# A change to a kernel

A Trainium2 kernel in raw Bass. Each change is traced through the code before it is run; then its result is given, and at the end why.

## The inputs

From the reference program:

~~~python
D_MODEL = 1024
BATCH = 1
SEQ = 256
DEPTH = 2
N_MIXERS = 2
N_CONV_LAYERS = (DEPTH + 1) // 2
N_ATTN_LAYERS = DEPTH // 2
D_FF = 2816
CONV_WIDTH = 3
HEAD_DIM = 64
N_HEADS = D_MODEL // HEAD_DIM
DILATION_GROUPS = ((128, 1), (512, 4), (2048, 16))
N_GROUPS = len(DILATION_GROUPS)
BLOCK = 128
N_BUCKETS = 32
MAX_EXACT = N_BUCKETS // 2
MAX_DISTANCE = 2048
RMS_EPS = 1e-6
NEG_INF = -1e30
DEPTH_2 = 1
RET_HEADS = 4
RET_DK = 128
RET_DV = D_MODEL // RET_HEADS
GDN_HEADS = 4
GDN_DK = 128
GDN_DV = D_MODEL // GDN_HEADS
CHUNK = 64
CONV_K = 4
N_GROUPS_2 = 4
EXPERTS_PER_GROUP = 4
TOP_K = 2
D_FF_EXPERT = 512
ROPE_BASE = 10000.0
NORM_EPS = 1e-6
L2_EPS = 1e-6
N_MOD = 6
RET_QK = RET_HEADS * RET_DK
RET_V = RET_HEADS * RET_DV
GDN_QK = GDN_HEADS * GDN_DK
GDN_V = GDN_HEADS * GDN_DV
IN_WIDTHS = (RET_QK, RET_QK, RET_V, RET_V, GDN_QK, GDN_QK, GDN_V, GDN_V, GDN_HEADS, GDN_HEADS, D_MODEL, D_MODEL)
D_IN = sum(IN_WIDTHS)
F32 = jnp.float32
_drawn_inputs = setup_inputs
def setup_inputs(seed=0):
    out = dict(first_inputs(seed))
    for name, value in second_inputs(seed + 1).items():
        if name != "x":
            out[name + "_2"] = value
    return out
def setup_inputs(seed=0):
    import zlib
    import numpy as np
    out = dict(_drawn_inputs(seed))
    spreads = {}
    factors = {'attn_q_gain': 7.848,
     'attn_k_gain': 7.566,
     'mod_b_2': 4.138,
     'norm_mix_w_2': 8.0,
     'gdn_a_log_2': 4.455,
     'gdn_dt_bias_2': 3.543,
     'gdn_norm_w_2': 8.0,
     'norm_ffn_w_2': 8.0,
     'b_group_2': 8.0,
     'b_router_2': 33.427}
    for name, (base, spread) in spreads.items():
        noise = np.random.default_rng([zlib.crc32(name.encode()), seed]).standard_normal(out[name].shape)
        drawn = base * np.exp(spread * noise) if base else spread * noise
        out[name] = jnp.asarray(drawn.astype(out[name].dtype))
    for name, factor in factors.items():
        out[name] = (out[name] * factor).astype(out[name].dtype)
    return out
~~~

## The kernel

This version passes the check below. Parts that the changes do not touch are left out, as marked.

~~~python
from contextlib import ExitStack
import numpy as np
import concourse.bass as bass
from concourse import mybir
F32 = mybir.dt.float32
F32R = mybir.dt.float32r
U32 = mybir.dt.uint32
ALU = mybir.AluOpType
ACT = mybir.ActivationFunctionType
AX_X = mybir.AxisListType.X
P = 128
T = 256
TT = T // P
D = 1024
KT = D // P
# ... lines 16 to 18 left out
EXPERTS, D_EXP = 16, 512
N_MOE = EXPERTS * D_EXP // STEP_F
# ... lines 21 to 28 left out
EPS = 1e-6
NEG = -1e30
UNIT = 2048
STAGE, GATE_ROW_AT = 94576, 86384
RAW = 6
SPLIT = 4
SCRATCH = 8192
U_FFN = 3 * N_FFN
U_CONV, U_ATT, U_MIX, U_OUT = 12, 36, 32, 4
U0 = {}
_at = 0
for _name, _n in (("ffn0", U_FFN), ("conv", U_CONV), ("conv_out", U_OUT), ("ffn1", U_FFN), ("ffn2", U_FFN),
                  ("att", U_ATT), ("att_out", U_OUT), ("ffn3", U_FFN), ("mix", U_MIX), ("mix_out", U_OUT),
                  ("moe", 3 * N_MOE)):
    U0[_name] = _at
    _at += _n
COL = {}
_at = 0
for _name, _n in (("ffn1", 16), ("mix", 16), ("ffn2", 16), ("conv", 24), ("nmix2", 8), ("nffn2", 8), ("c", 8),
                  ("qgain", 3), ("kgain", 3)):
    COL[_name] = _at
    _at += _n
ROWS_A = _at
for _name, _n in (("modb", 48), ("taps", 64)):
    COL[_name] = _at
    _at += _n
ROWS_B = _at - ROWS_A
N_COLS = _at
RQ, RK, RV, RG, GQKV, GZ, GA, GATE_A, GATE_B = 0, 512, 1024, 2048, 3072, 5120, 6144, 6152, 7176
D_IN = 8200
CHUNKS = (("rq", RQ), ("rk", RK), ("rv0", RV), ("rv1", RV + 512),
          ("gz0", GZ), ("gz1", GZ + 512), ("gb0", GATE_B), ("gb1", GATE_B + 512),
          ("rg0", RG), ("rg1", RG + 512), ("ga0", GATE_A), ("ga1", GATE_A + 512))
MOD_PAIR = {0: (0, 1), 1: (3, 4), 3: (2, 5)}
BRIDGE_START, BRIDGE_TABLES, BRIDGE_TURN, BRIDGE_ATT, BRIDGE_HIDDEN = 8, 4, 6, 12, 6
LEVELS = 7
# ... lines 65 to 70 stand in the diff
        ORDER = {
            "start_pool": (("eps_set", 1), ("ones_set", 1), ("zero_set", 1), ("gd_pad", 2), ("gx_zeroed", 2), ("back_ready", 2)),
            "start_scalar": (("first_hi", 1), ("second_hi", 1), ("cs_ready", 1)),
            "start_vector": (("first_lo", 1), ("second_lo", 1), ("bias_masked", 1)),
            "mix_scalar": (("wab_hi", 1), ("gab_sb", 1), ("gd_abs", 1), ("gd_exp", 2), ("gd_beta", 1), ("gd_tok0", 2), ("gd_sq", 2), ("gd_rms", 1), ("gd_egc", 2),
                           ("gd_decay", 2), ("gd_qkT", 4), ("gd_vtok0", 2), ("gd_at_copy", 2), ("ret_qkT", 4), ("gd_w_copy", 1),
                           ("gd_u_copy0", 2), ("gd_s_copy", 2), ("ret_ss0", 4), ("go_ss0", 4), ("ret_rms0", 1), ("go_rms0", 1),
                           ("ret_ss1", 4), ("go_ss1", 4), ("ret_rms1", 1), ("go_rms1", 1)),
            "mix_vector": (("wab_lo", 1), ("gd_x", 2), ("gd_tok1", 2), ("gd_small", 17), ("gd_ldb", 1), ("gd_ss", 2), ("gd_rstd", 2), ("gd_l2", 2),
                           ("gd_gc_copy", 2), ("gd_gld", 1), ("gd_rel", 8), ("gd_mask", 2), ("gd_a", 8), ("gd_off0", 2), ("gd_vtok1", 2),
                           ("gd_off1", 2), ("gd_u_copy1", 2), ("ret_dec0", 4), ("ret_dec1", 4), ("gd_vnew", 2), ("ret_rstd0", 1),
                           ("ret_y0", 4), ("go_rstd0", 1), ("go_y0", 4), ("ret_rstd1", 1), ("ret_y1", 4), ("go_rstd1", 1), ("go_y1", 4)),
            "mix_tensor": (("gab_T", 1), ("gab_mm", 1), ("gd_turned", 2), ("gd_gc", 1), ("gd_gb", 2), ("gd_qk_turned", 1), ("gd_vt0", 1), ("gd_kk", 2), ("gd_qk", 2),
                           ("gd_vt1", 1), ("gd_at", 2), ("ret_turned", 2), ("gd_w", 1), ("ret_score0", 2), ("gd_u", 2), ("ret_score1", 2),
                           ("gd_s", 1), ("gd_out0", 1), ("ret_out0", 1), ("gd_ws", 1), ("gd_out1", 1), ("ret_out1", 1)),
            "landed_a": (("bias_tile0", 256), ("gathered0", 64)),
            "landed_b": (("bias_tile1", 256), ("gathered1", 64)),
            "landed_c": (("wab_in", 16), ("gathered2", 64)),
            "landed_d": (("mirror_in", 16), ("gathered3", 48)),
            "landed_e": (("bias_in", 48), ("table_put", 64)),
            "landed_f": (("x_loaded0", 16),),
            "landed_g": (("x_loaded1", 16), ("table_rest", 96)),
            "landed_h": (("first_loaded", 32), ("rows_put", 32)),
            "moe_vector": (("rw_lo", 1), ("rt_gx", 1), ("rt_sx", 1), ("chosen", 2), ("order_ready", 1), ("rank_read", 1), ("slot_ready", 1), ("info_ready", 1),
# ... lines 95 to 101 stand in the diff
            done = 0
            for name, n in steps:
                AT[name], COUNTER[name] = done, counter
                done += n
        def S(name):
            name = COUNTER.get(name, name)
            if name not in sems:
                sems[name] = ctx.enter_context(nc.semaphore(name))
            return sems[name]
        def sb(name, shape, dt=F32, scope=ctx):
            return scope.enter_context(nc.sbuf_tensor(name, shape, dt))
        hi = [sb(f"hi{i}", [P, UNIT], F32R) for i in range(SPLIT)]
        raw, lo = [], []
        def unit_slot(i):
            with ExitStack() as sc:
                raw.append(sb(f"raw{i}", [P, UNIT], F32, sc))
            lo.append(sb(f"lo{i}", [P, UNIT], F32R))
        for i in range(RAW // 2):
            unit_slot(i)
        xT = sb("xT", [P, KT, 2, T], F32R)
        xT_hi, xT_lo = xT[:, :, 0, :], xT[:, :, 1, :]
        with ExitStack() as sc:
            w16 = sb("w16", [P, 2 * TT * D], F32, sc)
        with ExitStack() as sc:
            e_in = [sb(f"e_in{i}", [P, 4, 2 * P], F32R, sc) for i in range(4)]
        sb("w16_home", [P, 2 * TT * D])
        xn = w16[:, 0:TT * D].rearrange("p (t d) -> p t d", t=TT)
        val = w16[:, TT * D:2 * TT * D].rearrange("p (k t) -> p k t", k=KT)
        ps = ctx.enter_context(nc.psum_tensor("ps", [P, 8, 512], F32))
        GU = [(0, 1), (2, 3)]
        ACC = [4, 5, 6, 7]
        moe_rows = nc.dram_tensor("expert_rows", (2 * T, D), F32, kind="Internal")
        x_rows = nc.dram_tensor("token_rows", (T, D), F32, kind="Internal")
        slot_table = nc.dram_tensor("slot_table", (MOE_ROWS * P, 4), F32, kind="Internal")
        bias_vec = nc.dram_tensor("bias_by_distance", (ATT_G * HEADS, DIST), F32, kind="Internal")
        def ffn_memory(sc, tag):
# ... lines 138 to 235 left out
        with ExitStack() as sc:
# ... lines 237 to 252 left out
            halves = sb("halves", [P, 2, 512], F32, sc)
# ... lines 254 to 262 left out
            elog2 = sb("elog", [P, TT, EXPERTS], F32, sc)
            epick = sb("epick", [P, TT, GROUPS, EPG], F32, sc)
            choice = sb("choice", [P, TT, EPG], F32, sc)
            by_expert = sb("by_expert", [P, TT, 3, EXPERTS], F32, sc)
# ... lines 267 to 269 left out
            slot_at = sb("slot_at", [P, EXPERTS], F32, sc)
            before = sb("before", [P, TT, EXPERTS], F32, sc)
# ... lines 272 to 279 left out
        for i in range(RAW // 2, RAW):
# ... lines 281 to 296 left out
        def load_unit(sp, u, halves):
            if u >= RAW:
                sp.wait_ge(S("pair_used"), u - RAW + 1)
            for dst, src in halves:
                sp.dma_start(dst, src).then_inc(S(f"raw_loaded{u % RAW}"), 16)
        def load_tokens(sp, t):
            sp.dma_start(h[:, t, :], a["x"].rearrange("o (t p) d -> t p (o d)", p=P)[t]).then_inc(S(f"x_loaded{t}"), 16)
        def load_first_unit(sp, halves):
            for half, sem in zip(halves, ("first_loaded", "raw_loaded0")):
# ... lines 306 to 318 left out
        def round_unit(act, u):
            if ("a", u) in done:
                return
            act.wait_ge(S(f"raw_loaded{u % RAW}"), 32 * (u // RAW + 1))
            if u >= SPLIT:
                act.wait_ge(S("pair_used"), u - SPLIT + 1)
            nc.scalar.activation(hi[u % SPLIT][:, :], raw[u % RAW][:, :], ACT.Copy).then_inc(S("hi_ready"), 1)
        def split_unit(dve, u):
# ... lines 327 to 329 left out
            nc.vector.tensor_tensor(lo[u % RAW][:, :], raw[u % RAW][:, :], hi[u % SPLIT][:, :].bitcast(F32),
                                    ALU.subtract).then_inc(S("lo_ready"), 1)
        HALF = slice(0, UNIT // 2), slice(UNIT // 2, UNIT)
        def round_first_unit(act, half):
            act.wait_ge(S("raw_loaded0" if half else "first_loaded"), 32)
            nc.scalar.activation(hi[0][:, HALF[half]], raw[0][:, HALF[half]], ACT.Copy).then_inc(S("hi_ready" if half else "first_hi"), 1)
            done.add(("a", 0))
        def split_first_unit(dve, half):
            dve.wait_ge(S("hi_ready" if half else "first_hi"), 1 + (0 if half else AT["first_hi"]))
            nc.vector.tensor_tensor(lo[0][:, HALF[half]], raw[0][:, HALF[half]], hi[0][:, HALF[half]].bitcast(F32),
                                    ALU.subtract).then_inc(S("lo_ready" if half else "first_lo"), 1)
            done.add(("s", 0))
        def round_second_unit(act):
            act.wait_ge(S("raw_loaded1"), 32)
            for half in range(2):
                nc.scalar.activation(hi[1][:, HALF[half]], raw[1][:, HALF[half]], ACT.Copy).then_inc(S("hi_ready" if half else "second_hi"), 1)
            done.add(("a", 1))
        def split_second_unit(dve):
            for half in range(2):
                dve.wait_ge(S("hi_ready" if half else "second_hi"), 2 if half else AT["second_hi"] + 1)
                nc.vector.tensor_tensor(lo[1][:, HALF[half]], raw[1][:, HALF[half]], hi[1][:, HALF[half]].bitcast(F32),
# ... lines 351 to 354 left out
        def wait_used(eng, u):
            eng.wait_ge(S("pair_used"), u + 1)
# ... lines 357 to 359 left out
        def product(dst, w_hi, w_lo, x_hi, x_lo, start, stop):
            nc.tensor.matmul(dst, w_hi, x_hi, start=start, stop=False, skip_group_check=True)
            nc.tensor.matmul(dst, w_hi, x_lo, start=False, stop=False, skip_group_check=True)
            return nc.tensor.matmul(dst, w_lo, x_hi, start=False, stop=stop, skip_group_check=True)
        def unit_parts(u):
            return hi[u % SPLIT][:, :], lo[u % RAW][:, :]
        def out_products(u, o_hi, o_lo, k0, first, last, order, beside=lambda: None):
            w_hi, w_lo = (x.rearrange("p (k n) -> p k n", k=2) for x in unit_parts(u))
            for k, t in order:
                for n in range(2):
                    ts, ns = slice(t * P, t * P + P), slice(n * 512, n * 512 + 512)
                    last_mm = product(ps[:, ACC[2 * t + n], :], o_hi[:, k0 + k, ts], o_lo[:, k0 + k, ts],
                                      w_hi[:, k, ns], w_lo[:, k, ns], first and k == 0, last and k == 1)
                    beside()
            return last_mm
        def out_unit(pe, u, o_hi, o_lo, k0, first):
            pe_wait_unit(pe, u)
            out_products(u, o_hi, o_lo, k0, first, False,
                         [(k, t) for k in range(2) for t in range(TT)]).then_inc(S("pair_used"), 1)
        def out_pair(pe, u, parts, turn_first, turn_last=False, beside=lambda: None):
# ... lines 380 to 385 left out
            out_products(u, o_hi, o_lo, k0, False, False, [(0, 1), (1, 1)]).then_inc(S("pair_used"), 1)
# ... lines 387 to 390 left out
            out_products(u + 1, o_hi, o_lo, k0, False, True, [(1, 1)]).then_inc(S("pair_used"), 1)
# ... lines 392 to 395 left out
        def tok_products(u, half, bank, t, ready=lambda k: None, pick=every_second):
            w_hi, w_lo = (x.rearrange("p (k n) -> p k n", k=4) for x in unit_parts(u))
            for k in range(4):
                kk = 4 * half + k
                ready(kk)
                last = product(ps[:, bank, :], pick(xT_hi, kk, t), pick(xT_lo, kk, t), w_hi[:, k, :], w_lo[:, k, :], kk == 0, kk == KT - 1)
            return last
        def tok_unit(pe, u, half, banks):
# ... lines 404 to 406 left out
            last.then_inc(S("pair_used"), 1)
        def early_units(pe, u, n, turn_second, wait_half=None, bank_free=lambda: None, between=lambda: None, turn_at=(1, 5)):
            order = [(t, i) for t in range(TT) for i in range(2)] if wait_half is None else [(t, i) for i in range(2) for t in range(TT)]
            for t, i in order:
# ... lines 411 to 416 left out
                w_hi, w_lo = (x.rearrange("p (k n) -> p k n", k=KT) for x in unit_parts(u + i))
                ts = slice(t * P, t * P + P)
                for k in range(KT):
# ... lines 420 to 425 left out
                    last = product(ps[:, 2 * t + i, 0:T], xT_hi[:, k, ts], xT_lo[:, k, ts], w_hi[:, k, :], w_lo[:, k, :],
                                   k == 0, k == KT - 1)
                last.then_inc(S("pair_used" if t else "early"), 1)
# ... lines 429 to 447 left out
        def feat_unit(pe, u, bank):
            pe_wait_unit(pe, u)
            w_hi, w_lo = (x.rearrange("p (k n) -> p k n", k=KT) for x in unit_parts(u))
            for k in range(KT):
                for f in range(2):
                    fs = slice(f * P, f * P + P)
                    last = product(ps[:, bank, f * T:f * T + T], w_hi[:, k, fs], w_lo[:, k, fs], xT_hi[:, k, :],
                                   xT_lo[:, k, :], k == 0 and f == 0, k == KT - 1)
            last.then_inc(S("pair_used"), 1)
        def halves_k(u, src, nk):
            dst = raw[u % RAW][:, :].rearrange("p (k n) -> p k n", k=nk)
# ... lines 459 to 466 left out
        def halves_act(act, n, t):
            i = 2 * (n - 1) + t
            for c in range(2):
                act.wait_ge(S("h_ready" if c else "h_half"), i + 1)
                cs_ = slice(c * 512, c * 512 + 512)
# ... lines 472 to 479 left out
        def norm_dve(dve, n, t):
# ... lines 481 to 483 left out
            for c in range(2):
                cs_ = slice(c * 512, c * 512 + 512)
# ... lines 486 to 509 left out
        def turn_act(act, n, t, scale, shift=None):
            ts, q = slice(t * P, t * P + P), turned_together(n)
# ... lines 512 to 520 left out
        def turn_dve(dve, n, t, scale=None):
            ts = slice(t * P, t * P + P)
            if n in BY_VALUE:
                for q in range(4):
                    ks = slice(2 * q, 2 * q + 2)
                    dve.wait_ge(S("turned_val"), TURN_AT["turned_val", n] + 8 * t + 2 * q + 2)
                    nc.vector.tensor_copy(xT_hi[:, ks, ts], val[:, ks, ts]).then_inc(S("xT_hi_ready"), 1)
                    dve.wait_ge(S("xT_hi_ready"), TURN_AT["xT_hi_ready", n] + 4 * t + q + 1)
                    nc.vector.tensor_tensor(xT_lo[:, ks, ts], val[:, ks, ts], xT_hi[:, ks, ts].bitcast(F32),
# ... lines 530 to 546 left out
        def gated_border_dve(dve, n, gated):
            gate, add = gated
            gate(0)
# ... lines 550 to 552 left out
            gate(1)
# ... lines 554 to 603 left out
        def ffn_sp(sp, f, w_in, w_out, mod_src=None, mod_ring=None, mod_n=0):
            ins, outs = w_in.rearrange("(k p) f -> p k f", p=P), w_out.rearrange("(c p) n -> c p n", p=P)
            def load_in(i, ft):
                u = f.ab(i) + ft
                dst = raw[u % RAW][:, :].rearrange("p (k g n) -> p k g n", k=KT, g=2)
# ... lines 609 to 612 left out
                else:
                    load_unit(sp, u, [(dst[:, :, g, :], ins[:, :, g * D_FF + c:g * D_FF + c + P]) for g in range(2)])
            def load_out(j):
                u = f.out(j)
                dst = raw[u % RAW][:, :].rearrange("p (k n) -> p k n", k=2)
                load_unit(sp, u, [(dst[:, k, :], outs[2 * j + k, :, :]) for k in range(2)])
# ... lines 619 to 634 left out
        def piece(t, ft):
            return slice((2 * t + ft) * P, (2 * t + ft) * P + P)
# ... lines 637 to 683 left out
        def ffn_dve(dve, f, mod_ring=None, mod_part=None, mod_acc=None, mod_n=0):
            m, last = f.mem, N_FFN - 1
            def modulation(it, b):
                dve.wait_ge(S(f"mod_loaded{b}"), it * 32 + (mod_n * 128 + 32))
                for k in range(4):
                    kk = 4 * b + k
# ... lines 690 to 694 left out
                    if kk == 0:
                        ins = nc.vector.tensor_scalar(mod_part[:, :], src, cs[:, 0:1], None, ALU.mult)
                    else:
                        dst = mod_part[:, :] if kk < KT - 1 else mod_acc[:, it, :]
                        ins = nc.vector.scalar_tensor_tensor(dst, src, cs[:, kk:kk + 1], mod_part[:, :], ALU.mult, ALU.add)
# ... lines 700 to 713 left out
            def gated(j):
# ... lines 715 to 717 left out
                for ft in range(2):
                    ts = slice(ft * T, ft * T + T)
# ... lines 720 to 753 left out
        def ffn_pe(pe, f, n, turn_second, turn_first, wait_half=None, bank_free=lambda: None, between=lambda: None, beside=lambda: None):
            m = f.mem
            def gate_up(i, ft):
# ... lines 757 to 762 left out
                w_hi, w_lo = (x.rearrange("p (k g n) -> p k g n", k=KT, g=2) for x in unit_parts(u))
                for k in range(KT):
                    for g in range(2):
                        nc.tensor.matmul(ps[:, GU[ft][g], :], w_hi[:, k, g, :], xT[:, k, :, :], start=k == 0, stop=False,
                                         skip_group_check=True)
                        last = nc.tensor.matmul(ps[:, GU[ft][g], 0:T], w_lo[:, k, g, :], xT_hi[:, k, :], start=False,
                                                stop=k == KT - 1, skip_group_check=True)
                last.then_inc(S("pair_used"), 1)
# ... lines 771 to 856 left out
        def add_gated(dve, last_unit, v, tmp, n, banks=ACC):
            def gate(t):
# ... lines 859 to 864 left out
            def add(t):
                for c in range(2):
                    cs_ = slice(c * 512, c * 512 + 512)
                    dve.wait_ge(S("gated"), 4 * n + 2 * t + c + 1)
                    nc.vector.tensor_tensor(h[:, t, cs_], h[:, t, cs_], tmp[:, t, cs_], ALU.add).then_inc(S("h_ready" if c else "h_half"), 1)
            return gate, add
        def out_sp(sp, u0, w):
            src = w.rearrange("(k p) n -> p k n", p=P)
            for m in range(U_OUT):
                load_unit(sp, u0 + m, halves_k(u0 + m, src[:, 2 * m:2 * m + 2, :], 2))
# ... lines 875 to 887 left out
        def conv_sp(sp):
            src = a["conv_w_in"].rearrange("o (k p) n -> p (o k) n", p=P)
            for i in range(4):
                for part in range(3):
                    u = U0["conv"] + 3 * i + part
                    c = part * D + i * 256
                    load_unit(sp, u, halves_k(u, src[:, :, c:c + 256], KT))
# ... lines 895 to 982 left out
        def att_sp(sp):
            src = a["attn_w_qkv"].rearrange("o (k p) n -> p (o k) n", p=P)
            for ch in range(NCH):
                at = (6 * (ch // 6) + CHUNK_OF[ch % 6]) * 512
                for half in range(2):
                    u = U0["att"] + 2 * ch + half
                    load_unit(sp, u, halves_k(u, src[:, 4 * half:4 * half + 4, at:at + 512], 4))
# ... lines 990 to 1013 left out
        def att_pe(pe, n, turn_second, turn_first):
# ... lines 1015 to 1026 left out
            def first_chunk():
                def ready(t, kk):
                    wait_xT(pe, n, t, kk)
                    if (t, kk) == (0, 7):
                        turn_second()
                for t in range(TT):
                    for half in range(2):
                        if t == 0:
                            pe_wait_unit(pe, U0["att"] + half)
                        last = tok_products(U0["att"] + half, half, t, t, lambda kk: ready(t, kk), lambda x, k, t: x[:, k, t * P:t * P + P])
                        if t:
                            last.then_inc(S("pair_used"), 1)
# ... lines 1039 to 1158 left out
        def att_dve(dve, n):
# ... lines 1160 to 1202 left out
            def half_out(hf):
                dve.wait_ge(S("att_value"), 16 * (hf + 1))
                hs = slice(8 * hf, 8 * hf + 8)
# ... lines 1206 to 1244 left out
        def heads(fn):
            for hd in range(RH):
                last = fn(hd, slice(hd * P, hd * P + P))
# ... lines 1248 to 1250 left out
        def mix_sp(sp):
            src = a["w_in"].rearrange("o (k p) n -> p (o k) n", p=P)
            for m in range(8):
                u = U0["mix"] + m
                load_unit(sp, u, halves_k(u, src[:, :, GQKV + m * 256:GQKV + m * 256 + 256], KT))
            for c, (_, col) in enumerate(CHUNKS):
                for half in range(2):
                    u = U0["mix"] + 8 + 2 * c + half
                    load_unit(sp, u, halves_k(u, src[:, 4 * half:4 * half + 4, col:col + 512], 4))
# ... lines 1260 to 1288 left out
        def chunk_half(pe, j, pair):
# ... lines 1290 to 1292 left out
            w_hi = hi[u % SPLIT][:, :].rearrange("p (k n) -> p k n", k=4)
            w_lo = lo[u % RAW][:, :].rearrange("p (k n) -> p k n", k=4)
            for t in range(TT):
                if c and half == pair == 0:
                    pe.wait_ge(S("proj_copy"), 2 * (c - 1) + t + 1)
                ts = slice(t * P, t * P + P)
                for k in range(2 * pair, 2 * pair + 2):
                    kk = 4 * half + k
                    last = product(ps[:, t, :], xT_hi[:, kk, ts], xT_lo[:, kk, ts], w_hi[:, k, :], w_lo[:, k, :],
                                   kk == 0, kk == KT - 1)
                if half == pair == 1 and t == 0:
                    last.then_inc(S("proj_t0"), 1)
            if pair == 1:
                last.then_inc(S("pair_used"), 1)
# ... lines 1307 to 1422 left out
        def gdn_scores_pe(pe):
            pe.wait_ge(S("gd_qkT"), AT["gd_qkT"] + 4)
            for t in range(TT):
                ts = slice(t * P, t * P + P)
                heads(lambda hd, c: nc.tensor.matmul(ps[:, 4 + t, c], gT[:, 1, hd, ts], gT[:, 1, hd, ts], start=True, stop=True,
                                                     skip_group_check=True)).then_inc(S("gd_kk"), 1)
            for t in range(TT):
                ts = slice(t * P, t * P + P)
# ... lines 1431 to 1526 left out
        def ret_out_pe(pe, hp):
# ... lines 1528 to 1532 left out
            for i in range(2):
                hd, c = 2 * hp + i, i * DV
                v = slice(hd * DV, hd * DV + DV)
# ... lines 1536 to 1551 left out
        def mix_proj_act(act):
# ... lines 1553 to 1595 left out
            def post(c):
                kind = CHUNKS[c][0]
                half = int(kind[2]) if len(kind) == 3 else 0
                hs = slice(half * 512, half * 512 + 512)
# ... lines 1600 to 1766 left out
        def mix_proj_dve(dve):
# ... lines 1768 to 1802 left out
            def gate(c):
# ... lines 1804 to 1808 left out
            for p in range(N_HALF):
# ... lines 1810 to 1836 left out
                if p == 16:
                    gate(6)
                if p == 17:
                    gdn_vnew_dve(dve)
                if p == 18:
                    gate(7)
# ... lines 1843 to 1846 left out
                if p == 20:
                    gate(8)
# ... lines 1849 to 1851 left out
                if p == 22:
                    gate(9)
                if p == 23:
                    gate(10)
                    merge(dve, 0)
            merged_lo_dve(dve, 0)
            gate(11)
# ... lines 1859 to 2011 left out
        def ret_norm_dve(dve, hp):
            hs = slice(2 * hp, 2 * hp + 2)
# ... lines 2014 to 2030 left out
        def merge(dve, hf):
            dve.wait_ge(S("sig_used"), 5 + hf)
            dve.wait_ge(S("go_y1"), AT["go_y1"] + 4)
            hs = slice(hf * 512, hf * 512 + 512)
            nc.vector.tensor_tensor(gr[:, :, hs], gr[:, :, hs], gg[:, :, hs], ALU.add).then_inc(S("merged"), 1)
        def merged_lo_dve(dve, hf):
            for b in range(2):
                ks = slice(4 * hf + 2 * b, 4 * hf + 2 * b + 2)
                dve.wait_ge(S("mo_hi"), 2 * hf + b + 1)
                nc.vector.tensor_tensor(xT_lo[:, ks, :], ps[:, 2 + b, :].rearrange("p (k t) -> p k t", k=2),
                                        xT_hi[:, ks, :].bitcast(F32), ALU.subtract).then_inc(S("mo_lo"), 1)
        KINDS = "-DLLDLLdLLSSLSSL"
        N_POS = EXPERTS
        H = P // 2
# ... lines 2045 to 2059 left out
        FIRST_ROUTED = U0["moe"] + 6
# ... lines 2061 to 2064 left out
        BLOCKS, WIDTH, N_BLOCKS = {0: (0, 1)}, {0: P, 1: P}, 2
# ... lines 2066 to 2090 left out
        def parts_of(j):
            return ((0, 4), (4, 8)) if rows_in(j) == P else ((0, 8),)
        XPARTS = []
        for _n in range(1, N_POS):
            _rows = [HOME[b][0] for b in BLOCKS[_n]]
            if _n in HEAVY:
                _rows += [_rows[1] + 1]
                XPARTS += [(_rows[0], 0), (_rows[1], 0)] + [(_rows[2], p) for p in range(2)]
                XPARTS += [(j, 1) for j in _rows[0:2] if len(parts_of(j)) == 2]
            elif _n not in PAIRED and _n not in BETWEEN:
                XPARTS += [(_rows[0], p) for p in range(len(parts_of(_rows[0])))]
        XPART = {jp: q for q, jp in enumerate(XPARTS)}
        LAST_PART = {j: XPART[j, len(parts_of(j)) - 1] for j in range(N_ROWS)}
# ... lines 2104 to 2106 left out
        for _q, (_j, _p) in reversed(list(enumerate(XPARTS))):
            _first = min(GUU[POSITION[b]][2 * _p] for b in ROWS[_j])
            _at = max(min(_at - 2, _first - 4), FIRST_ROUTED - 2)
            X_AFTER[_q] = _at
        _at = FIRST_ROUTED - 3
# ... lines 2112 to 2131 left out
        def gu_bank(b):
            return 2 * GU_PAIR[b]
# ... lines 2134 to 2212 left out
        def moe_pool(pool):
# ... lines 2214 to 2233 left out
                                        None, bounds_check=2 * T - 1, oob_is_err=False).then_inc(S(f"y_stored{i % YS}"), 16)
            pool.wait_ge(S("rows_put"), AT["rows_put"] + 32)
            pool.wait_ge(S("first_rows"), AT["first_rows"] + 1)
            for j in range(3):
                gather(j)
            pool.wait_ge(S("rows_zeroed"), 80)
            pool.wait_ge(S("slot_ready"), AT["slot_ready"] + 1)
            for t in range(TT):
                for c in range(2):
                    pool.indirect_dma_start(slot_table.ap(), bass.IndirectOffsetOnAxis(slot_of[:, 2 * t + c:2 * t + c + 1], 0),
                                            slot_ids[:, t, c, :], None, bounds_check=N_ROWS * P - 1,
                                            oob_is_err=False).then_inc(S("table_put"), 16)
            pool.wait_ge(S("table_rest"), AT["table_rest"] + 16 * TABLE_REST)
            gather(3)
            nc.gpsimd.tensor_scalar(back_kept[:, :], slot_no[:, 0:T], tab[:, HOME[BLOCKS[KEPT][0]][0], 3:4], None,
                                    ALU.is_equal).then_inc(S("back_ready"), 1)
            nc.gpsimd.tensor_scalar(back_last[:, :], slot_no[:, 0:T], tab_last[:, 3:4], None, ALU.is_equal).then_inc(S("back_ready"), 1)
            rows, stored = 4, 0
            for u in range(FIRST_ROUTED, LAST_UNIT + 1):
                while rows < N_ROWS and X_AFTER[LAST_PART[rows - 4]] <= u:
                    gather(rows)
                    rows += 1
                while stored < len(Y_ORDER) and y_due(POSITION[Y_ORDER[stored]]) <= u:
                    scatter(stored, Y_ORDER[stored])
                    stored += 1
            for i in range(stored, len(Y_ORDER)):
                scatter(i, Y_ORDER[i])
        def moe_sp(sp):
            gate, up_ = (a[w].rearrange("o g e (k p) f -> p (o g e) k f", p=P) for w in ("w_gate", "w_up"))
            down_ = a["w_down"].rearrange("o g e (k p) n -> p (o g e) k n", p=P)
            expert = {0: None}
            def pick_expert(src, n, ks):
                if n == 0:
                    return src[:, 0, ks, :]
                return src[:, bass.ds(expert[n], 1), ks, :].rearrange("p e k f -> p (e k) f")
            def load(n, kind, i):
# ... lines 2270 to 2280 stand in the diff
                sp.wait_ge(S("table_put"), AT["table_put"] + 64)
                sp.wait_ge(S("first_rows"), AT["first_rows"] + 3)
                sp.dma_start(tab[:, 3:N_ROWS, :], rows[:, 3:N_ROWS, :]).then_inc(S("table_rest"), 16)
                for i, n in enumerate(BETWEEN):
                    s = SLOT[BLOCKS[n][0]]
                    sp.dma_start(tab_b[0:H, i, :], slot_table.ap()[s:s + H, :]).then_inc(S("table_rest"), 16)
                s = SLOT[BLOCKS[LAST][0]]
                for x in range(2):
                    sp.dma_start(tab_last[x * H:x * H + H, :], slot_table.ap()[s:s + H, :]).then_inc(S("table_rest"), 16)
            for step in SEQUENCE[0:6]:
                load(*step)
            for t in range(TT):
                sp.wait_ge(S("xtok0"), AT[f"xtok{t}"] + 2)
                sp.dma_start(x_rows.ap()[t * P:t * P + P, :], xtok[:, t, :]).then_inc(S("rows_put"), 16)
            sp.wait_ge(S("order_ready"), AT["order_ready"] + 1)
            for i, (n, kind, part) in enumerate(SEQUENCE[6:]):
                if n not in expert:
                    expert[n] = sp.value_load(order[0:1, RANK[n]:RANK[n] + 1], min_val=1, max_val=EXPERTS - 1)
                load(n, kind, part)
                if i == 7:
                    tables()
            for i in range(YS):
                sp.wait_ge(S(f"y_stored{i}"), 16 * len(Y_ORDER[i::YS]))
            sp.wait_ge(S("x_parted"), len(XPARTS))
            for t in range(TT):
                for c in range(2):
                    r = (c * TT + t) * P
                    sp.dma_start(y_back[:, t, c, :], moe_rows.ap()[r:r + P, :]).then_inc(S(f"y_loaded{t}"), 16)
        def router_act(act):
            act.wait_ge(S("router_const"), 80)
            nc.scalar.activation(rw_hi[:, :, :], rw[:, :, :], ACT.Copy).then_inc(S("rw_hi"), 1)
        def moe_act(act):
            u0 = U0["moe"]
            def token_rows(t):
                act.wait_ge(S("x_back0"), AT[f"x_back{t}"] + 1)
                for c in range(2):
                    nc.scalar.activation(xtok[:, t, c * 512:c * 512 + 512], ps[:, 6 + c, :], ACT.Copy).then_inc(S("xtok0"), 1)
            def silu(n):
                for b in BLOCKS[n]:
                    if light(b):
                        continue
                    if n == 0 and b == 0:
                        act.wait_ge(S("dense_up"), AT["dense_up"] + 1)
# ... lines 2324 to 2327 left out
                    nc.scalar.activation(prod[b % 2][:, :], ps[:, gu_bank(b), :], ACT.Silu).then_inc(S("e_silu"), 1)
                    if n == 0:
                        yield
            def lower_half(n):
                for b in BLOCKS[n]:
                    if light(b):
# ... lines 2334 to 2336 left out
                        nc.scalar.activation(halves[0:H, :, :], ps[H:P, gu_bank(b):gu_bank(b) + 2, :], ACT.Copy).then_inc(S("e_lower"), 1)
            def light_silu(n):
                for b in BLOCKS[n]:
                    if light(b):
                        act.wait_ge(S("e_sum"), LIGHTS.index(b) + 1)
                        act.wait_ge(S("e_turned"), b - 1)
                        nc.scalar.activation(prod[b % 2][0:H, :], halves[0:H, 0, :], ACT.Silu).then_inc(S("e_silu"), 1)
# ... lines 2344 to 2361 left out
            def x_hi(q):
# ... lines 2363 to 2365 left out
            def dense_copy(t):
                if t:
                    wait_used(act, DNU[0][1])
                else:
                    act.wait_ge(S("dense_y"), AT["dense_y"] + 1)
                for c in range(2):
                    nc.scalar.activation(dacc[:, t, c * 512:c * 512 + 512], ps[:, y_bank(t) + c, :], ACT.Copy).then_inc(S("dacc"), 1)
            def due(u):
# ... lines 2374 to 2376 left out
                for q in range(len(XPARTS)):
                    if X_AFTER[q] + 4 == u:
                        x_hi(q)
# ... lines 2380 to 2407 left out
            round_unit(act, FIRST_ROUTED)
            next(dense_silu)
            inner_hi(1)
            round_unit(act, FIRST_ROUTED + 1)
            dense_copy(0)
            for u in range(FIRST_ROUTED + 2, LAST_UNIT + 1):
                if u == FIRST_ROUTED + 3:
# ... lines 2415 to 2428 left out
        def moe_dve(dve):
# ... lines 2430 to 2443 left out
            dve.wait_ge(S("rt_mm"), AT["rt_mm"] + 1)
# ... lines 2445 to 2476 left out
            dve.wait_ge(S("rank_mm"), AT["rank_mm"] + 1)
            counts = ps[:, 4, 2 * EXPERTS + 1:3 * EXPERTS]
            then(nc.vector.scalar_tensor_tensor(key[:, :], counts, 16.0, moe_cols[:, 1:EXPERTS], ALU.mult, ALU.subtract))
# ... lines 2480 to 2482 left out
            then(nc.vector.tensor_tensor(table[:, :, :], perm[:, :, :], rows_bc(moe_cols[:, 1:EXPERTS], 15), ALU.mult))
# ... lines 2484 to 2486 left out
            then(nc.vector.tensor_reduce(slot_at[:, 1:EXPERTS], table[:, :, :].rearrange("p r e -> p e r"), AX_X, ALU.add))
# ... lines 2488 to 2491 left out
            nc.vector.tensor_tensor(before[:, :, :], ps[:, 4, 0:2 * EXPERTS].rearrange("p (t e) -> p t e", t=TT), rows_bc(slot_at[:, :], TT),
                                    ALU.add).then_inc(S("rank_read"), 1)
            dve.wait_ge(S("rank_read"), AT["rank_read"] + 1)
            for t in range(TT):
                then(nc.vector.tensor_tensor(by_expert[:, t, 0:2, :], by_expert[:, t, 0:2, :], before[:, t:t + 1, :].to_broadcast([P, 2, EXPERTS]),
# ... lines 2497 to 2512 left out
            def sum_halves(n):
                for b in BLOCKS[n]:
                    if light(b):
                        dve.wait_ge(S("e_lower"), LIGHTS.index(b) + 1)
                        nc.vector.tensor_tensor(halves[0:H, :, :], ps[0:H, gu_bank(b):gu_bank(b) + 2, :], halves[0:H, :, :],
                                                ALU.add).then_inc(S("e_sum"), 1)
            def light_gate(n):
                for b in BLOCKS[n]:
                    if light(b):
# ... lines 2522 to 2524 left out
                        nc.vector.scalar_tensor_tensor(prod[b % 2][0:H, :], prod[b % 2][0:H, :], slot_column(b, 2),
                                                       halves[0:H, 1, :], ALU.mult, ALU.mult).then_inc(S("e_prod"), 1)
# ... lines 2527 to 2531 left out
            def gated(b, w):
                dve.wait_ge(S("e_silu"), b + 1)
                nc.vector.scalar_tensor_tensor(prod[b % 2][:, :], prod[b % 2][:, :], w, ps[:, gu_bank(b) + 1, :], ALU.mult,
# ... lines 2535 to 2544 left out
            def x_lo(q):
                dve.wait_ge(S("x_part_hi"), q + 1)
                dst, src = x_part(q, 1)
                nc.vector.tensor_tensor(dst, src, x_part(q, 0)[0].bitcast(F32), ALU.subtract).then_inc(S("x_part_lo"), 1)
# ... lines 2549 to 2552 left out
            def due(u):
# ... lines 2554 to 2556 left out
                for q in range(len(XPARTS)):
                    if X_AFTER[q] + 4 == u:
                        x_lo(q)
# ... lines 2560 to 2577 left out
            dve.wait_ge(S("first_rows_mm"), AT["first_rows_mm"] + 1)
# ... lines 2579 to 2584 left out
            split_unit(dve, FIRST_ROUTED)
            inner_lo(1)
            split_unit(dve, FIRST_ROUTED + 1)
            for u in range(FIRST_ROUTED + 2, LAST_UNIT + 1):
# ... lines 2589 to 2594 left out
            for c in range(2):
                cs_ = slice(c * 512, c * 512 + 512)
# ... lines 2597 to 2601 left out
            for c in range(2):
                cs_ = slice(c * 512, c * 512 + 512)
# ... lines 2604 to 2608 left out
            for t in range(TT):
                for c in range(2):
                    cs_ = slice(c * 512, c * 512 + 512)
                    dve.wait_ge(S("returned"), AT["returned"] + 2 * t + c + 1)
                    then(nc.vector.tensor_tensor(ysb_all[:, t, cs_], ps[:, RETURN_BANK[t] + c, :], gate_row[:, 1, cs_], ALU.mult))
                for c in range(2):
                    cs_ = slice(c * 512, c * 512 + 512)
# ... lines 2616 to 2621 left out
        def x_of(b, k):
            j, second = HOME[b]
            x, w = x_buffer(j)[:, k, :], WIDTH[b]
            at = second * 2 * H
            return x[:, at:at + w], x[:, at + w:at + 2 * w], x[:, at:at + 2 * w]
        def x_part(q, lo_part):
            j, p = XPARTS[q]
            k0, k1 = parts_of(j)[p]
# ... lines 2630 to 2639 left out
        def router_pe(pe, n, t):
            if t == 0:
                pe.wait_ge(S("rw_lo"), AT["rw_lo"] + 1)
            ts = slice(t * P, t * P + P)
            for k in range(KT):
                wait_xT(pe, n, t, k)
                last = product(ps[:, 4, t * 20:t * 20 + 20], xT_hi[:, k, ts], xT_lo[:, k, ts], rw_hi[:, k, :], rw_lo[:, k, :],
                               k == 0 and t == 0, k == KT - 1)
            if t:
                last.then_inc(S("rt_mm"), 1)
        def rank_pe(pe):
            pe.wait_ge(S("chosen"), AT["chosen"] + 2)
            pe.wait_ge(S("moe_const"), 80)
            chosen = [by_expert[:, t, 2, :] for t in range(TT)]
            E = EXPERTS
            nc.tensor.matmul(ps[:, 4, 0:E], strict[:, :], chosen[0], start=True, stop=True, skip_group_check=True)
            nc.tensor.matmul(ps[:, 4, E:2 * E], strict[:, :], chosen[1], start=True, stop=False, skip_group_check=True)
            nc.tensor.matmul(ps[:, 4, E:2 * E], ones[:, :], chosen[0], start=False, stop=True, skip_group_check=True)
            nc.tensor.matmul(ps[:, 4, 2 * E:3 * E], ones[:, :], chosen[0], start=True, stop=False, skip_group_check=True)
            nc.tensor.matmul(ps[:, 4, 2 * E:3 * E], ones[:, :], chosen[1], start=False, stop=True, skip_group_check=True).then_inc(S("rank_mm"), 1)
        def moe_pe(pe, n0, turn_second):
            def back_turn(t):
                if t:
                    pe.wait_ge(S("xtok0"), AT["xtok0"] + 2)
                for k in range(KT):
                    ins = nc.tensor.transpose(ps[:, 6 + k // 4, (k % 4) * P:(k % 4) * P + P], val[:, k, t * P:t * P + P], ident[:, :])
                ins.then_inc(S("x_back0"), 1)
            def x_turn(q):
                j, p = XPARTS[q]
                w = rows_in(j)
                k0, k1 = parts_of(j)[p]
                if q:
                    pe.wait_ge(S("x_part_lo"), q)
                else:
                    pe.wait_ge(S("xtok0"), AT["xtok1"] + 2)
                if p == 0:
                    pe.wait_ge(S(f"gathered{j % 4}"), AT[f"gathered{j % 4}"] + 16 * (j // 4 + 1))
                for k in range(k0, k1):
                    ins = nc.tensor.transpose(ps[:, 7, (k - k0) * w:(k - k0) * w + w], gx[j % 4][0:w, k * P:k * P + P], ident[0:w, 0:w])
                ins.then_inc(S("x_parted"), 1)
# ... lines 2680 to 2686 stand in the diff
                for x, b in enumerate(blocks):
# ... lines 2688 to 2705 stand in the diff
            def turn(b):
                pe.wait_ge(S("e_prod"), b + 1)
                if b in SECOND:
                    warm(BRIDGE_HIDDEN, gu_bank(b))
                if b:
                    pe.wait_ge(S("e_lo"), b)
                w = WIDTH[b]
                for k in range(4):
                    ins = nc.tensor.transpose(ps[:, 6, k * w:k * w + w], prod[b % 2][0:w, k * P:k * P + P], ident[0:w, 0:w])
                ins.then_inc(S("e_turned"), 1)
            def down_unit(n, i):
                u = DNU[n][i]
                pe_wait_unit(pe, u)
                w_hi, w_lo = (x.rearrange("p (k n) -> p k n", k=2) for x in unit_parts(u))
                blocks = BLOCKS[n][::-1] if i else BLOCKS[n]
                for x, b in enumerate(blocks):
                    if i == 0:
                        wait_banks(pe, "d", b)
                        pe.wait_ge(S("e_lo"), b + 1)
                    o_hi, o_lo = inner(0, b), inner(1, b)
                    for k in range(2):
                        f = 2 * i + k
                        for c in range(2):
                            cs_ = slice(c * 512, c * 512 + 512)
                            dst = ps[:, y_bank(b) + c, :]
                            if light(b):
                                both = e_in[(b - 2) % 4][:, f, 0:2 * H]
                                nc.tensor.matmul(dst, both, w_hi[:, k, cs_], start=f == 0, stop=False, skip_group_check=True)
# ... lines 2734 to 2739 stand in the diff
                        last.then_inc(S("y_odd"), 1)
                last.then_inc(S("pair_used"), 1)
# ... lines 2742 to 2748 stand in the diff
                        wait_xT(pe, n0, 0, kk)
                    for g in range(2):
                        last = product(ps[:, gu_bank(b) + g, :], xT_hi[:, kk, ss], xT_lo[:, kk, ss], w_hi[:, k, g, :], w_lo[:, k, g, :],
                                       kk == 0, kk == KT - 1)
                if b:
                    last.then_inc(S("pair_used"), 1)
                elif i == 3:
                    last.then_inc(S("dense_up"), 1)
            def dense_down(i, t):
                u = DNU[0][i]
                pe_wait_unit(pe, u)
                w_hi, w_lo = (x.rearrange("p (k n) -> p k n", k=2) for x in unit_parts(u))
                if i == 0:
                    pe.wait_ge(S("e_lo"), t + 1)
                o_hi, o_lo = inner(0, t), inner(1, t)
                for k in range(2):
                    f = 2 * i + k
                    for c in range(2):
                        cs_ = slice(c * 512, c * 512 + 512)
                        last = product(ps[:, y_bank(t) + c, :], o_hi[:, f, :], o_lo[:, f, :], w_hi[:, k, cs_], w_lo[:, k, cs_], f == 0, f == 3)
                if t:
                    last.then_inc(S("pair_used"), 1)
                elif i:
                    last.then_inc(S("dense_y"), 1)
            def first_rows():
                pe.wait_ge(S("info_ready"), AT["info_ready"] + 1)
                for j in range(3):
                    for q in range(4):
                        last = nc.tensor.matmul(ps[:, 7, 4 * j:4 * j + 4], in_slot[:, q, j * P:j * P + P], slot_info[:, q // 2, q % 2, :],
                                                start=q == 0, stop=q == 3, skip_group_check=True)
                last.then_inc(S("first_rows_mm"), 1)
            def give_back(t, back, y_hi, y_lo, hi_ready, lo_ready, first):
                for c in range(2):
                    cs_, dst = slice(c * 512, c * 512 + 512), ps[:, RETURN_BANK[t] + c, :]
                    pe.wait_ge(S(hi_ready), AT[hi_ready] + c + 1)
                    nc.tensor.matmul(dst, back[:, t * P:t * P + P], y_hi[:, cs_], start=first, stop=False, skip_group_check=True)
# ... lines 2785 to 2799 left out
            dense_up(0, 0)
            router_pe(pe, n0, 0)
            turn_second()
            dense_up(1, 0)
            router_pe(pe, n0, 1)
            back_turn(0)
            dense_up(0, 1)
            dense_up(1, 1)
            back_turn(1)
            rank_pe(pe)
            dense_up(2, 0)
            dense_up(3, 0)
            dense_up(2, 1)
            pe.wait_ge(S("xtok0"), AT["xtok1"] + 2)
            turn(0)
            dense_up(3, 1)
# ... lines 2816 to 2833 left out
            pe.wait_ge(S("x_part_lo"), len(XPARTS))
# ... lines 2835 to 2986 left out
def constants():
# ... lines 2988 to 3011 left out
    moe_cols = np.concatenate([np.tile(np.concatenate([np.arange(EXPERTS), slot_of_rank, [NO_SLOT]]), (P, 1))], axis=1)
# ... lines 3013 to 3058 left out
~~~

## The check

Each version is built for the chip and then run in the instruction-level simulator with its race detector on. The run must end, and the outputs must be finite and agree with the reference within bounds. A version can fail by a data race, a semaphore race, a deadlock, NaN or inf, wrong values, a read of memory that it has not written, or a refusal by the build. The simulator fills memory that was never written with NaN and refuses most reads of bytes that still belong to an earlier tile.

## Change 1, to the kernel above

~~~diff
--- before.py
+++ after.py
@@ -65,6 +65,7 @@
 YS = 4
 DIST = 512
 ODD, EVEN = 0, 256
+HALVES_USED = 78
 def build(nc, a, out):
     with ExitStack() as ctx:
         sems = {}
@@ -95,7 +96,7 @@
                            ("first_rows", 3),
                            ("kept_lo", 2), ("rows_added0", 1), ("last_lo", 2), ("rows_added1", 1)),
             "moe_scalar": (("rw_hi", 1), ("rt_exp0", 1), ("xtok0", 2), ("rt_exp1", 1), ("xtok1", 2), ("dacc", 4), ("kept_hi", 2), ("last_hi", 2)),
-            "moe_tensor": (("rt_mm", 1), ("x_back0", 1), ("x_back1", 1), ("rank_mm", 1), ("dense_up", 1), ("first_rows_mm", 1), ("dense_y", 1), ("returned", 4)),
+            "moe_tensor": (("rt_mm", 1), ("x_back0", 1), ("x_back1", 1), ("rank_mm", 1), ("dense_up", 1), ("first_rows_mm", 1), ("dense_y", 1), ("half_used", HALVES_USED), ("returned", 4)),
         }
         AT, COUNTER = {}, {}
         for counter, steps in ORDER.items():
@@ -2270,11 +2271,18 @@
                 u = UNIT_OF[n, kind, i]
                 if kind == "g":
                     ks = slice(2 * i, 2 * i + 2)
-                    dst = raw[u % RAW][:, :].rearrange("p (k g f) -> p k g f", k=2, g=2)
-                    load_unit(sp, u, [(dst[:, :, 0, :], pick_expert(gate, n, ks)), (dst[:, :, 1, :], pick_expert(up_, n, ks))])
+                    dst = raw[u % RAW][:, :].rearrange("p (h k f) -> p h k f", k=2, h=2)
+                    halves = [(dst[:, 0, :, :], pick_expert(gate, n, ks)), (dst[:, 1, :, :], pick_expert(up_, n, ks))]
                 else:
                     dst = raw[u % RAW][:, :].rearrange("p (k n) -> p k n", k=2)
-                    load_unit(sp, u, [(dst[:, k:k + 1, :], pick_expert(down_, n, slice(2 * i + k, 2 * i + k + 1))) for k in range(2)])
+                    halves = [(dst[:, k:k + 1, :], pick_expert(down_, n, slice(2 * i + k, 2 * i + k + 1))) for k in range(2)]
+                if u - RAW < FIRST_ROUTED:
+                    load_unit(sp, u, halves)
+                    return
+                sp.wait_ge(S("half_used"), AT["half_used"] + u - RAW - FIRST_ROUTED + 1)
+                sp.dma_start(*halves[0]).then_inc(S(f"raw_loaded{u % RAW}"), 16)
+                sp.wait_ge(S("pair_used"), u - RAW + 1)
+                sp.dma_start(*halves[1]).then_inc(S(f"raw_loaded{u % RAW}"), 16)
             def tables():
                 rows = slot_table.ap().rearrange("(j p) c -> p j c", p=P)
                 sp.wait_ge(S("rows_put"), AT["rows_put"] + 32)
@@ -2680,7 +2688,7 @@
             def gate_up_unit(n, i):
                 u = GUU[n][i]
                 pe_wait_unit(pe, u)
-                w_hi, w_lo = (x.rearrange("p (k g f) -> p k g f", k=2, g=2) for x in unit_parts(u))
+                w_hi, w_lo = (x.rearrange("p (g k f) -> p k g f", k=2, g=2) for x in unit_parts(u))
                 blocks = BLOCKS[n]
                 if i == 0 and n in HEAVY and EARLIER["g", blocks[0]][0] == "g":
                     blocks = blocks[::-1]
@@ -2688,18 +2696,21 @@
                     if i == 0:
                         wait_banks(pe, "g", b)
                     for k in range(2):
-                        kk = 2 * i + k
-                        if kk in (0, 4):
+                        if 2 * i + k in (0, 4):
                             j = HOME[b][0]
-                            pe.wait_ge(S("x_part_lo"), XPART[j, min(kk // 4, len(parts_of(j)) - 1)] + 1)
-                        x_hi, x_lo, both = x_of(b, kk)
-                        for g in range(2):
-                            dst = ps[:, gu_bank(b) + g, :]
+                            pe.wait_ge(S("x_part_lo"), XPART[j, min((2 * i + k) // 4, len(parts_of(j)) - 1)] + 1)
+                    for g in range(2):
+                        dst = ps[:, gu_bank(b) + g, :]
+                        for k in range(2):
+                            kk = 2 * i + k
+                            x_hi, x_lo, both = x_of(b, kk)
                             if light(b):
                                 nc.tensor.matmul(dst, both, w_hi[:, k, g, :], start=kk == 0, stop=False, skip_group_check=True)
                                 last = nc.tensor.matmul(dst, both, w_lo[:, k, g, :], start=False, stop=kk == KT - 1, skip_group_check=True)
                             else:
                                 last = product(dst, x_hi, x_lo, w_hi[:, k, g, :], w_lo[:, k, g, :], kk == 0, kk == KT - 1)
+                        if g == 0 and x == len(blocks) - 1:
+                            last.then_inc(S("half_used"), 1)
                     if x == 0 and u in TURN_IN:
                         turn(TURN_IN[u])
                 last.then_inc(S("pair_used"), 1)
@@ -2734,6 +2745,8 @@
                                 last = nc.tensor.matmul(dst, both, w_lo[:, k, cs_], start=False, stop=f == 3, skip_group_check=True)
                             else:
                                 last = product(dst, o_hi[:, f, :], o_lo[:, f, :], w_hi[:, k, cs_], w_lo[:, k, cs_], f == 0, f == 3)
+                        if k == 0 and x == len(blocks) - 1:
+                            last.then_inc(S("half_used"), 1)
                         if u in TURN_IN and (x, k) == ((0, 1) if n in HEAVY else (0, 0)):
                             turn(TURN_IN[u])
                     if i and b in SECOND:
@@ -2742,7 +2755,7 @@
             def dense_up(i, b):
                 u = GUU[0][i]
                 pe_wait_unit(pe, u)
-                w_hi, w_lo = (x.rearrange("p (k g f) -> p k g f", k=2, g=2) for x in unit_parts(u))
+                w_hi, w_lo = (x.rearrange("p (g k f) -> p k g f", k=2, g=2) for x in unit_parts(u))
                 for k in range(2):
                     ss, kk = slice(b * P, b * P + P), 2 * i + k
                     if b == i == 0:
~~~

### Trace

1. The diff, hunk by hunk.
 - Top: adds `HALVES_USED = 78`.
 - ORDER: `moe_tensor` gets `("half_used", HALVES_USED)` between `dense_y` and `returned`.
 - `load`: the gate/up raw layout changes from (k g f) to (h k f). For units past the first six routed, the first half waits on `half_used` and the second on `pair_used`.
 - `gate_up_unit`: weight view becomes `(g k f)`, g becomes the outer loop, the `x_part_lo` waits are hoisted, and `half_used` is incremented after g=0 of the last block.
 - `down_unit`: `half_used` is incremented after k=0 of the last block.
 - `dense_up`: weight view becomes `(g k f)`.

2. Layout. A raw slot has 2048 fp32 columns. The load puts the gate at columns 0..1023 (h=0, k=0..1, 512 each) and the up half at 1024..2047. Both `gate_up_unit` and `dense_up` view hi and lo as `"p (g k f) -> p k g f"`, so `w_hi[:, k, g, :]` starts at g*1024 + k*512. The halves agree. `pick_expert(gate, n, ks)` has shape [P, 2, 512], as does `dst[:, 0, :, :]`. The down halves are `dst[:, k:k+1, :]`, columns 0..1023 for k=0. Rounding and splitting are elementwise over the whole slot, so they do not depend on layout.

3. Is a half overwritten while still read? `unit_slot` closes raw's scope before allocating `lo`, so `lo[i]` lies over `raw[i]`, and the readers to protect include PE reads of `lo`. In `gate_up_unit` the increment sits on the last matmul of g=0 of the last block. Earlier blocks' g=0 matmuls were issued before it, and the Trainium skill (TensorE page) states that matmuls start and complete in program order. In `down_unit`, k=0 of the last block is likewise the last use of columns 0..1023. PE came through `pe_wait_unit`, which comes after ACT and DVE have used raw. The first half is safe; the second waits for `pair_used` at u-RAW+1 as before.

4. Can `raw_loaded` be met early? Unit u needs 32*(u//RAW+1). Its two DMAs give 16 each and both are needed. The next unit in that slot cannot start its first half before PE consumed unit u, which follows the ACT wait. Holds.

5. Does the SP queue stall? For u the first half waits on a PE event of unit u-6, and the second on that unit's end. Neither PE event depends on a later load, so no cycle is added here.

6. PSUM accumulation in `gate_up_unit`. With g outer, for i=0 bank `gu_bank(b)` gets start at kk=0, then kk=1; then the next bank. Each bank is its own group, with one start and one stop at kk=7 (i=3, k=1). The order of sums inside each bank is unchanged. The hoisted waits run before any x read: kk 0 at i=0 and kk 4 at i=2, both with k=0. No loss.

7. Count of `half_used`. Slots on counter `moe_tensor` are assigned by `AT[name], COUNTER[name] = done, counter` and `done += n`. Before `half_used`: rt_mm 1, x_back0 1, x_back1 1, rank_mm 1, dense_up 1, first_rows_mm 1, dense_y 1, so AT = 7. Then `returned` gets AT = 7 + 78 = 85, and four increments should take it to 89.
 How many increments occur? A gate unit holds two of eight k tiles, so four per expert; a down unit holds two of four f tiles, so two per expert: six. `EXPERTS = 16`, and `for step in SEQUENCE[0:6]` with `FIRST_ROUTED = U0["moe"] + 6` gives the first six to position 0. `N_POS = EXPERTS` and the 16 letters of `KINDS` leave positions 1..15, each with its own expert weights: 90 routed units. As a cross-check, U0 reserves `3 * N_MOE`; an FFN input unit has 128 columns and an output unit two 128-row tiles, so STEP_F is 256 and 3*32 = 96 = 6 + 90.

8. Does every routed unit increment once? In `gate_up_unit` the condition `g == 0 and x == len(blocks) - 1` is met exactly once, light or not. In `down_unit`, `k == 0 and x == len(blocks) - 1` is also met once. 15*4 + 15*2 = 90. The PE calling loop is left out, but the loads run over all of SEQUENCE and the new wait itself reaches AT + (95-6-6+1) = AT + 84 for the last unit, already above 78. So 78 cannot be the total: had PE made only 78, the last loads would need values belonging to `returned`.

9. Loads with that count. First trip: u = FIRST_ROUTED+6 waits 7+1 = 8, unit FIRST_ROUTED's own increment. Middle: u = FIRST_ROUTED+45 waits 7+40. Last: 7+84 = 91, met by the 84th increment. `dense_y` and the others lie below 8; position 0's units go before position 1's in `pair_used` numbering, so loads see the right events.

10. Who waits on names after `half_used`? Only `returned`: `dve.wait_ge(S("returned"), AT["returned"] + 2 * t + c + 1)`, values 86, 87, 88, 89. After all routed units the counter stands at 7 + 90 = 97. So all four waits are already met by `half_used` increments 79 to 82, made some eight units before the end.

11. Does another wait hold DVE back? The guarded instruction reads `ps[:, RETURN_BANK[t] + c, :]` and writes `ysb_all`. PE writes that bank in `give_back` with `nc.tensor.matmul(dst, back..., y_hi...)`, after waiting on hi/lo readiness such as `last_lo`, which DVE increments just before this loop. When DVE has issued its last `last_lo` piece, PE is only released to start the final return matmuls, while DVE moves on to the wait that should await their completion. That wait passes at 97 ≥ 86. Nothing printed between them orders the matmul writes before the read. The PSUM page says PE writing and VectorE reading one bank and quadrant at once is a collision.

12. Is it a semaphore race instead? All increments of the counter come from PE in program order, so each value is met by a determined increment; it is simply the wrong one. The result is an unordered PE write and DVE read.

13. Weighing: layout, slot reuse, accumulation and loads hold. The undercount of 12 puts `returned` below the counter's value, so the final read of the return banks is unordered with PE's writes on any schedule. The forecast is a data race on PSUM, reported before the wrong sums are compared.

Verdict before the run: it fails with a data race (chance of passing: 4 in 100).

### Result

The version failed with a data race.

~~~text
PsumBankConflict: PSUM bank conflict (core 0): DVE READ(ps) and the earlier PE WRITE(ps) both use PSUM bank 2, partitions 0-31, and nothing orders them: the earlier instruction is PE instruction #9286 and engine DVE is only synchronized with PE instructions through #9279.
Prior Instruction I-17756 :  PE Matmult wait:S[moe_scalar]>=14 out=[dt.float32@ps_set+1024:[[4096, 128], [1, 512]]] in=[dt.float32r@last_hi_set:[[1024, 128], [1, 512]], dt.float32r@back_last_set:[[256, 128], [1, 128]]] start_tensor_calc=False stop_tensor_calc=False tile_size=(128, 128) tile_position=(0, 0) 
Current Instruction I-7336 : DVE TensorTensor wait:S[moe_tensor]>=86 out=[dt.float32@ysb_set:[[4096, 128], [1, 512]]] in=[dt.float32@ps_set+1024:[[4096, 128], [1, 512]], dt.float32@gate_row_set+1024:[[2048, 128], [1, 512]]] op=AluOpType.mult  update:S[rt_step]++1
~~~

## Trying a fix

Steps 7, 8 and 10 found it: DVE's `moe_tensor>=86` is `returned`'s first value, met by routed-unit increments, so bank 2 is read without order after PE #9286. `HALVES_USED` must equal the 90 increments; deriving it from `EXPERTS` moves `AT["returned"]` to 97.

~~~diff
--- before.py
+++ after.py
@@ -66,5 +66,5 @@
 DIST = 512
 ODD, EVEN = 0, 256
-HALVES_USED = 78
+HALVES_USED = 6 * (EXPERTS - 1)
 def build(nc, a, out):
     with ExitStack() as ctx:
~~~

With 90, the four `returned` waits become 98 to 101, which only the four return increments can meet; the load waits keep their values 8 to 91. The new risk is a count too high: if the left-out sequence ran fewer than 90 routed units, DVE would wait forever. Fifteen positions with six units each, and 96 reserved units less six dense ones, speak against that. A second fault in the half loads could still show. Chance of passing: 94 in 100.

The patched version passed the check.

The patched version passed, so the count of 90, which rested on a left-out calling loop and unit sequence, fits the simulator's run; it was not run on a chip. The patch cures the fault: the four `returned` waits again answer to the return matmuls. It adds no wait and gives up no part of the change, and the half loads keep their early start. No other place to mend shows in the printed lines.

## Why change 1 failed

The rule is in the code: `AT[name], COUNTER[name] = done, counter` followed by `done += n` gives each step its base on a shared semaphore, so where a later name on that semaphore is waited on, a declared count must equal the increments made.

Before the change, `returned` followed `dense_y` directly and had base 7. No increment came between the two, so its four waits could be met only by the return matmuls.

On a chip (not run) harm is settled by the PSUM page: a TensorE write and a VectorE read of one bank and quadrant are not arbitrated, and DVE may also read unfinished sums.

The trace in hindsight. The forecast was right. Step 7 decided it, with step 10, and their totals recount correctly. In step 10, "some eight units before the end" fits only increment 82; increment 79 comes eleven units before the last.

Step 4 is loose: "before PE consumed unit u" is false, since `half_used` fires when PE has finished the unit's first half only. `pe_wait_unit` still precedes it, so the conclusion stands.

Step 3 rests on the left-out body of `pe_wait_unit`, and step 11 on left-out lines for when DVE increments `last_lo`. Step 11 also takes `last_lo` as what releases PE into the final matmuls. The colliding one waits for `last_hi`, as `give_back` and the message show, so it does not need `last_lo`; the missing order is the same.

The patched version, which differs in the one constant, settles the doubts on layout, half-slot reuse and accumulation for the simulator.

To carry over. When a change adds a step to a counter shared by position, count its increments over the whole loop nest and compare with the declared number, because every later name on that counter waits at an offset built from it.
